# A change to a kernel

A Trainium2 kernel in raw Bass for eight cores. Each change is traced through the code before it is run; then its result is given, and at the end why.

## The inputs

From the reference program:

~~~python
D_MODEL = 1024
BATCH = 1
SEQ = 16384
DEPTH = 1
HEAD_DIM = 64
ATTN_GROUPS = ((128, 1), (512, 4), (2048, 16))
HEADS_PER_GROUP = 4
N_ATTN_HEADS = HEADS_PER_GROUP * len(ATTN_GROUPS)
ATTN_WIDTH = N_ATTN_HEADS * HEAD_DIM
ATTN_OUT_WIDTH = HEADS_PER_GROUP * HEAD_DIM
POOL_WINDOWS = (2, 4, 8, 16)
POOL_GROUP_WIDTH = D_MODEL // 16
POOL_WIDTH = POOL_GROUP_WIDTH * len(POOL_WINDOWS)
N_BRANCHES = 2
IN_WIDTH = 3 * ATTN_WIDTH + POOL_WIDTH + N_BRANCHES * D_MODEL
FFN_HIDDEN = -(-8 * D_MODEL // (3 * 256)) * 256
ROPE_THETA = 10000.0
EPS = 1e-6
NEG_INF = -1e30
kernel_name = "hybrid_dilated_attn_pool_gated_swiglu"
def setup_inputs(seed: int = 0) -> dict:
    key = jax.random.key(seed)
    ks = jax.random.split(key, 13)
    f32 = jnp.float32
    def w(k, shape, fan_in):
        return jax.random.normal(k, shape, f32) * (fan_in ** -0.5)
    def gain(k, n):
        return 1.0 + 0.1 * jax.random.normal(k, (DEPTH, n), f32)
    return {
        "x": jax.random.normal(ks[0], (BATCH, SEQ, D_MODEL), f32),
        "g_pre_mix": gain(ks[1], D_MODEL),
        "w_in": w(ks[2], (DEPTH, D_MODEL, IN_WIDTH), D_MODEL),
        "w_pool_mix": w(ks[3], (DEPTH, len(POOL_WINDOWS), POOL_GROUP_WIDTH, POOL_GROUP_WIDTH), POOL_GROUP_WIDTH),
        "pool_scale": gain(ks[4], POOL_WIDTH),
        "w_proj_attn": w(ks[5], (DEPTH, ATTN_OUT_WIDTH, D_MODEL), ATTN_OUT_WIDTH),
        "w_proj_pool": w(ks[6], (DEPTH, POOL_WIDTH, D_MODEL), POOL_WIDTH),
        "w_out": w(ks[7], (DEPTH, D_MODEL, D_MODEL), D_MODEL),
        "g_post_mix": gain(ks[8], D_MODEL),
        "g_pre_ffn": gain(ks[9], D_MODEL),
        "w_gate_up": w(ks[10], (DEPTH, D_MODEL, 2 * FFN_HIDDEN), D_MODEL),
        "w_down": w(ks[11], (DEPTH, FFN_HIDDEN, D_MODEL), FFN_HIDDEN),
        "g_post_ffn": gain(ks[12], D_MODEL),
    }
~~~

## The kernel

This version passes the check below. Parts that the changes do not touch are left out, as marked.

~~~python
import numpy as np
import concourse.bass as bass
import concourse.mybir as mybir
from concourse.bass_utils import run_bass_kernel_spmd
F32 = mybir.dt.float32
BF16 = mybir.dt.bfloat16
AF = mybir.ActivationFunctionType
ALU = mybir.AluOpType
NCORES = 8
S = 16384
D = 1024
T = S // NCORES
NT = T // 128
HT = 2048
FF = 2816
NJ = FF // 128
EPS = 1e-6
KB = 1024
DEBUG_TAPS = False
class Ev:
    __slots__ = ("sem", "val")
    def __init__(self, sem, val):
        self.sem = sem
        self.val = val
class Eng:
    def __init__(self, name):
        self.name = name
        self.ops = []
        self.meta = []
        self.sem = None
        self.count = 0
        self.seen = {}
# ... lines 33 to 46 left out
    def op(self, fn, waits=(), signal=True):
        self.wait(*waits)
        if signal:
            self.count += 1
            sem, val = self.sem, self.count
            self.meta.append(("inc", id(sem), 1))
            self.ops.append(lambda e, fn=fn, sem=sem: fn(e).then_inc(sem, 1))
            return Ev(sem, val)
        self.ops.append(lambda e, fn=fn: fn(e))
        return None
    def last(self):
        return Ev(self.sem, self.count) if self.count else None
    def dma(self, out, in_, dsem, waits=(), **kw):
        self.wait(*waits)
        dsem.count += 16
        sem = dsem.sem
        self.meta.append(("inc", id(sem), 16))
        self.ops.append(lambda e, out=out, in_=in_, sem=sem, kw=kw: e.dma_start(out=out, in_=in_, **kw).then_inc(sem, 16))
        return Ev(sem, dsem.count)
class DSem:
    def __init__(self, sem):
        self.sem = sem
        self.count = 0
class Prog:
# ... lines 71 to 83 left out
    def new_sem(self, name):
        cm = self.nc.semaphore(name)
        h = cm.__enter__()
        self._ctx.append(cm)
        return h
    def dsem(self, name):
        return DSem(self.new_sem(name))
    def sb(self, name, shape, dtype, off):
        esz = 2 if dtype == BF16 else 4
        n = 1
        for s_ in shape[1:]:
            n *= s_
        assert off % 32 == 0, (name, off)
        assert off + n * esz <= ARENA_BYTES, (name, off, n * esz)
        self.nsb += 1
        return self.nc.alloc_sbuf_tensor_at("%s_%d" % (name, self.nsb), list(shape), dtype, offset=ARENA_BASE + off)
    def barrier(self):
        evs = [e.last() for e in self.cengs]
        for e in self.engs:
            e.wait(*evs)
# ... lines 104 to 130 left out
            def _(e):
                for f in self.pe.ops:
                    f(e)
            @block.scalar
            def _(e):
                for f in self.act.ops:
                    f(e)
            @block.vector
            def _(e):
                for f in self.dve.ops:
                    f(e)
            @block.gpsimd
            def _(e):
                for f in self.pool.ops:
                    f(e)
            @block.sync
            def _(e):
                for f in self.sp.ops:
                    f(e)
        for cm in reversed(self._ctx):
            cm.__exit__(None, None, None)
ARENA_BASE = 18432
ARENA_BYTES = 229376 - ARENA_BASE
class Ring:
    def __init__(self, items):
        self.items = list(items)
        self.free = [None] * len(self.items)
        self.i = 0
    def get(self):
        k = self.i % len(self.items)
        self.i += 1
        return k, self.items[k], self.free[k]
    def release(self, k, ev):
        self.free[k] = ev
def build_program(taps=(), stop_after=None):
    nc = bass.Bass("TRN2", target_bir_lowering=False)
    def din(name, shape, dt=F32):
        return nc.dram_tensor(name, list(shape), dt, kind="ExternalInput").ap()
# ... lines 169 to 189 left out
    out_d = nc.dram_tensor("out", [T, D], F32, kind="ExternalOutput").ap()
    x1s_d = nc.dram_tensor("x1s", [T, D], F32, kind="Internal").ap()
    tap_d = {}
    for name, shape, dt in taps:
        tap_d[name] = nc.dram_tensor("tap_" + name, list(shape), dt, kind="ExternalOutput").ap()
    P = Prog(nc)
    pe, act, dve, pool, sp = P.pe, P.act, P.dve, P.pool, P.sp
    d_tap = P.dsem("d_tap")
    def tap(name, ap):
        if name not in tap_d:
            return
        P.barrier()
        nd = len(tap_d[name].shape)
        idx = tuple(slice(None) for _ in range(nd))
        evt = sp.dma(tap_d[name][idx], ap, d_tap)
        for e_ in P.engs:
            e_.wait(evt)
    def finish():
        P.barrier()
        P.run()
        pscm.__exit__(None, None, None)
        return nc
    pscm = nc.psum_tensor("ps", [128, 8, 512], F32)
# ... lines 213 to 215 left out
    def take(nbytes):
        nonlocal o
        r = o
        o += (nbytes + 63) // 64 * 64
        return r
# ... lines 221 to 236 left out
    R_HT = take(32 * KB)
    R_K = take(35328)
    R_Q = take(24 * KB)
    R_V = take(36480)
    R_W = take(24 * KB)
    R_WS = take(8 * KB)
    R_ST = take(17 * KB)
    R_ZT = take(8 * KB)
    R_YP = take(8 * KB)
    R_PT = take(4 * KB)
    R_END = o
# ... lines 248 to 252 left out
    KOFF = [1920, 1536, 0]
    qT = P.sb("qT", [128, 6, 2048], BF16, R_Q)
    R_X = R_V + 8 * KB
    v_part = [(0, 16, P.sb("vA0", [128, 16, 4, 64], BF16, R_V)), (16, 48, P.sb("vA1", [128, 32, 4, 64], BF16, R_X)),
              (48, 69, P.sb("vA2", [128, 21, 4, 64], BF16, R_X + 16512))]
    def v_blk(blk):
        for lo, hi, t in v_part:
            if lo <= blk < hi:
                return t[:, blk - lo, :, :]
# ... lines 262 to 273 left out
    def wload(group, out, in_, waits=()):
        if group not in wld_sem:
            wld_sem[group] = P.dsem("d_w_" + group)
        wld_ev[group] = pool.dma(out, in_, wld_sem[group], waits=list(waits))
    def load_wk(g):
        for c in (6 + 2 * g, 7 + 2 * g):
            wload("wk%d" % g, wqk[:, c, :, :], wk_d[c - 6])
    def load_wv(g):
        wload("wv%d" % g, wvr[:, 2 - g, :, :], wv_d[g])
    def load_wq(g):
        for c in (2 * g, 2 * g + 1):
            wload("wq%d" % g, wqk[:, c, :, :], wq_d[c])
# ... lines 286 to 289 left out
    def rstd_chain(ev_ss, col):
        if rstd_mode["act"]:
            e1 = act.op(lambda e: e.activation(out=msA[:, col:col + 1], in_=ssA[:, col:col + 1], func=AF.Sqrt, scale=1.0 / D, bias=EPS), waits=[ev_ss])
            return dve.op(lambda e: e.reciprocal(out=rsA[:, col:col + 1], in_=msA[:, col:col + 1]), waits=[e1])
        e1 = pool.op(lambda e: e.tensor_scalar(out=msA[:, col:col + 1], in0=ssA[:, col:col + 1], scalar1=1.0 / D, scalar2=EPS,
                                               op0=ALU.mult, op1=ALU.add), waits=[ev_ss])
        e2 = pool.op(lambda e: e.tensor_tensor(out=rsA[:, col:col + 1], in0=msA[:, col:col + 1], in1=nhalf[:, :], op=ALU.pow), waits=[e1])
        return e2
    NXB = 10
# ... lines 299 to 304 left out
    def sq_accum(in_ap, col, waits, jl=None, st=None):
        jl = junks if jl is None else jl
        st = junk_st if st is None else st
        k = st["i"] % 2
        st["i"] += 1
        ev = act.op(lambda e: e.activation(out=jl[k][:, :], in_=in_ap, func=AF.Square, accum_out=ssA[:, col:col + 1]),
                    waits=list(waits) + [st["ev"][k]])
        st["ev"][k] = ev
        return ev
# ... lines 314 to 318 left out
    hTc = P.sb("hTc", [128, 8, 512], BF16, R_Q + 16 * KB)
    hTd = P.sb("hTd", [128, 8, 128], BF16, R_X + 14 * KB)
    str_pe = {}
    ev_hc = {}
    NTH = HT // 128
    hTf = P.sb("hTf", [128, 8, 1024], F32, R_HT)
    xld, xcol, xss, xrs, xsc, hev = {}, {}, {}, {}, {}, {}
    def x_buf(i):
        n = i - NTH
        if n < 0:
            return i % NXB, xst[i % NXB][:, :].rearrange("p (a b) -> p a b", a=2)
        if 4 <= n < 8:
            return NXB + n - 4, hTf[:, 2 * (n - 4):2 * (n - 4) + 2, 512:1024]
        return n % 4, xst[n % 4][:, :].rearrange("p (a b) -> p a b", a=2)
    def x_load(i):
        xb, buf = x_buf(i)
        src = xh[i * 128:(i + 1) * 128, :] if i < NTH else xo[(i - NTH) * 128:(i - NTH + 1) * 128, :]
        xld[i] = sp.dma(buf, src.rearrange("p (a b) -> p a b", a=2), d_x[xb], waits=[xst_free[xb]])
    def t_sq(i):
        col = xcol[i] = ss_col[0] % 48
        ss_col[0] += 1
        jk = junk_st["i"] % 2
        junk_st["i"] += 1
        ev = act.op(lambda e: e.activation(out=junks[jk][:, :].rearrange("p (a b) -> p a b", a=2), in_=x_buf(i)[1], func=AF.Square,
                                           accum_out=ssA[:, col:col + 1]), waits=[xld[i], junk_st["ev"][jk]])
        junk_st["ev"][jk] = ev
        if i < NTH:
            xrs[i] = rstd_chain(ev, col)
        else:
            xss[i] = act.op(lambda e: e.activation(out=msA[:, col:col + 1], in_=ssA[:, col:col + 1], func=AF.Sqrt, scale=1.0 / D, bias=EPS), waits=[ev])
    def t_rc(i):
        col = xcol[i]
        xrs[i] = dve.op(lambda e: e.reciprocal(out=rsA[:, col:col + 1], in_=msA[:, col:col + 1]), waits=[xss[i]])
    def t_xs(i, on_act):
        xb, buf = x_buf(i)
        b3, col = i % 3, xcol[i]
        dst = xsb[b3][:, :].rearrange("p (a b) -> p a b", a=2)
        if on_act:
            ev = act.op(lambda e: e.activation(out=dst, in_=buf, func=AF.Copy, scale=rsA[:, col:col + 1]), waits=[xrs[i], xsb_free[b3]])
        else:
            ev = dve.op(lambda e: e.tensor_scalar(out=dst, in0=buf, scalar1=rsA[:, col:col + 1], scalar2=None, op0=ALU.mult),
                        waits=[xrs[i], xsb_free[b3]])
        xst_free[xb] = ev
        xsc[i] = ev
# ... lines 363 to 381 left out
    def t_hc(i):
        c0, c1 = i % 8 * 128, 128 * (i % 4) + 32 * (i // 4)
        ev_hc[i] = act.op(lambda e: e.activation(out=hTc[:, :, c1:c1 + 32], in_=hTs[:, :, c0 + 96:c0 + 128], func=AF.Copy), waits=[hev[i]])
    pj_ring = Ring([2, 3, 4, 5, 6, 7])
    def proj_fm(wfn, rhsfn, n, extra_waits=()):
        k_, bank, fr = pj_ring.get()
        pe.wait(fr, bank_free[bank], *extra_waits)
        ev = None
        for k in range(8):
            ev = pe.op(lambda e, k=k: e.matmul(ps[:, bank, 0:n], lhsT=wfn(k), rhs=rhsfn(k), start=(k == 0), stop=(k == 7)),
                       signal=(k == 7))
        return k_, bank, ev
    RS = R_V + 8 * KB
    cs = [P.sb("cs%d" % i, [128, 2, 512], F32, off) for i, off in enumerate((RS, RS + 4 * KB, R_V, R_V + 4 * KB))]
    qb_t = [P.sb("qb%d" % i, [128, 512], BF16, RS + 8 * KB + i * KB) for i in range(2)]
    t1_t = [P.sb("t1_%d" % i, [128, 512], F32, RS + 10 * KB + i * 2 * KB) for i in range(2)]
    assert RS + 16 * KB <= R_X + 16512
    t2_t = [P.sb("t2b_%d" % i, [128, 512], F32, R_WS + 4 * KB + i * 2 * KB) for i in range(2)]
    d_cs = [P.dsem("d_cs%d" % i) for i in range(4)]
    cs_free = [None] * 4
    cs_left = [0] * 4
    def load_tables(b, col0, nuse):
        assert cs_left[b] == 0
        cs_left[b] = nuse
        sp.dma(cs[b][:, 0, :], cos_d[:, col0:col0 + 512], d_cs[b], waits=[cs_free[b]])
        return b, sp.dma(cs[b][:, 1, :], sin_d[:, col0:col0 + 512], d_cs[b])
    DIL = (1, 4, 16)
    def q_dst(c, b):
        g = c // 2
        if g == 0:
            return qT[:, c, b * 512:(b + 1) * 512]
        n = 512 // DIL[g]
        return qT[:, c, :].rearrange("p (r L) -> p r L", r=DIL[g])[:, :, b * n:(b + 1) * n]
    def k_dst(g, pr, e0, n):
        return kT[g][:, pr, e0 - KOFF[g]:e0 - KOFF[g] + n]
# ... lines 417 to 427 left out
        def form(t):
            return t.rearrange("p (r j) -> p r j", r=16) if g == -3 else t
        def tab_ap(j):
            return cs[csb][:, j, :].rearrange("p (r j) -> p r j", r=16)[:, :, 24:32] if g == -3 else cs[csb][:, j, t0:t0 + n]
# ... lines 432 to 452 left out
    def rope_unit(chunk, src, n, g, tab, dst, waits, t0=0):
        u = rope_state["u"]
        rope_state["u"] += 1
        ub = u % 2
        k_, bank, ev = proj_fm(lambda k: wqk[:, chunk, k, :], lambda k: src[:, k, :], n, waits)
        ev_qb = act.op(lambda e: e.activation(out=qb_t[ub][:, 0:n], in_=ps[:, bank, 0:n], func=AF.Copy),
                       waits=[ev, rope_state["qb_free"][ub]])
        rope_flush()
        rope_state["pending"] = (ub, n, g, bank, k_, ev, ev_qb, tab[0], t0, tab[1], dst)
    sw_tiles = [(R_V, R_V + 4 * KB), (R_END, R_ZT + 6 * KB), (R_WS + 4 * KB, R_V + 6 * KB), (RS + 8 * KB, RS + 12 * KB)]
    t12_t = [P.sb("t12_%d" % i, [128, 2, 512], F32, o12) for i, (o12, _) in enumerate(sw_tiles)]
    t2s_t = [P.sb("t2s_%d" % i, [128, 512], F32, o2) for i, (_, o2) in enumerate(sw_tiles)]
# ... lines 465 to 508 left out
    def blk_idx(g, s_, m):
        if g == 0:
            return 48 if m == 0 else 31 + m
        if g == 1:
            return 49 + s_ if m == 0 else 16 + 4 * s_ + (m - 1)
        return 53 + s_ if m == 0 else s_
    def k_stream(q, pr):
        c0 = q % 2 * 512
        dst = kT[2][:, pr, 512 * q:512 * q + 512].rearrange("p (r L) -> p r L", r=4)
        rope_unit(10 + pr, hTs[:, :, c0:c0 + 512], 512, -1, tab_h[q], dst, [wld_ev["wk2"], [hev[t] for t in range(4 * q, 4 * q + 4)]])
        str_pe[("k", q)] = pe.last()
    def v_stream(r):
        c0 = r % 8 * 128
        v_block(wvr, 2, lambda k: hTs[:, k, c0:c0 + 128], blk_idx(2, r, 0), extra_waits=[wld_ev["wv2"], hev[r]], evac="act" if r % 4 == 0 else "dve")
        str_pe[r] = pe.last()
    def k_halo(g, pr):
        if g:
            dst = kT[1][:, pr, 0:512].rearrange("p (s L) -> p s L", s=4)
            rope_unit(8 + pr, hTc, 512, -2, tab_n, dst, [wld_ev["wk1"], ev_hc[NTH - 1]])
        else:
            rope_unit(6 + pr, hTd, 128, -3, tab_n, kT[0][:, pr, 0:128], [wld_ev["wk0"], ev_hd])
    def v_halo(g, r, evac):
        fn = (lambda k: hTc[:, k, 128 * r:128 * r + 128]) if g else (lambda k: hTd[:, k, :])
        v_block(wvr, g, fn, blk_idx(g, r, 0), extra_waits=[wld_ev["wv%d" % g], ev_hc[NTH - 1], ev_hd], evac=evac)
# ... lines 533 to 600 left out
    def u_halo(c):
        k_, bank, ev = proj_fm(lambda k: wu_t[c][:, k, :], lambda k: hTu[:, k, :], 16, [wld_ev["wu"], ev_hu])
        ev2 = dve.op(lambda e: e.tensor_copy(out=uh[:, c, :], in_=ps[:, bank, 0:16]), waits=[ev])
        pj_ring.release(k_, ev2)
        bank_free[bank] = ev2
    L = 2064
    LH = 1040
# ... lines 608 to 611 left out
    Z0 = P.sb("Z0", [128, 512], F32, R_ZT + 4 * KB)
    assert R_ST + 8256 + 8320 <= R_ZT and RS + 14 * KB + 2056 <= R_X + 16512
    zT = P.sb("zT", [128, 2, 2048], BF16, R_ZT)
    ypool = zT
    ev_X = [[], []]
    def u_unit(c, b):
        k_, bank, ev = proj_fm(lambda k: wu_t[c][:, k, :], lambda k: hT[:, k, b * 512:(b + 1) * 512], 512)
        ev2 = act.op(lambda e: e.activation(out=Xc[c][:, 16 + b * 512:16 + (b + 1) * 512], in_=ps[:, bank, 0:512], func=AF.Copy),
                     waits=[ev])
        pj_ring.release(k_, ev2)
        bank_free[bank] = ev2
        ev_X[c].append(ev2)
    ev_wz = [None, None]
    def pool_mean(c, p0, S, X, t0, n, ev):
        p1 = p0 + 64
        ev = dve.op(lambda e: e.scalar_tensor_tensor(out=zT[p0:p1, c, t0:t0 + n], in0=S, scalar=invw[p0:p1, c:c + 1],
                                                     in1=X[p0:p1, t0 + 16:t0 + 16 + n], op0=ALU.mult, op1=ALU.subtract), waits=[ev])
        if t0 == 0:
            ev = dve.op(lambda e: e.tensor_tensor(out=S[:, 0:16], in0=S[:, 0:16], in1=invc[p0:p1, c, :], op=ALU.mult), waits=[ev])
            ev = dve.op(lambda e: e.tensor_tensor(out=zT[p0:p1, c, 0:16], in0=S[:, 0:16], in1=X[p0:p1, 16:32], op=ALU.subtract), waits=[ev])
        ev_wz[c] = ev
    def window_c0(q):
        X, t0, st = Xc[0], 512 * q, {}
        def y1():
            st[0] = dve.op(lambda e: e.tensor_tensor(out=Y0[:, :], in0=X[:, t0 + 14:t0 + 528], in1=X[:, t0 + 13:t0 + 527], op=ALU.add),
                           waits=ev_X[0] + [ev_wz[0], xst_free[2:4]])
        def z1():
            st[1] = dve.op(lambda e: e.tensor_tensor(out=Z0[64:128, :], in0=Y0[64:128, 2:514], in1=Y0[64:128, 0:512], op=ALU.add), waits=[st[0]])
        return [y1, z1, lambda: pool_mean(0, 0, Y0[0:64, 2:514], X, t0, 512, st[1]), lambda: pool_mean(0, 64, Z0[64:128, :], X, t0, 512, st[1])]
    def window_c1(hh):
        X, t0, st = Xc[1], 1024 * hh, {}
        def y1():
            st[0] = dve.op(lambda e: e.tensor_tensor(out=Y1[:, 1:LH], in0=X[:, t0 + 1:t0 + LH], in1=X[:, t0:t0 + LH - 1], op=ALU.add),
                           waits=ev_X[1] + [ev_wz[0], ev_wz[1]])
        def z1():
            st[1] = dve.op(lambda e: e.tensor_tensor(out=Z1[:, 3:LH], in0=Y1[:, 3:LH], in1=Y1[:, 1:LH - 2], op=ALU.add), waits=[st[0]])
        def y2():
            st[2] = dve.op(lambda e: e.tensor_tensor(out=Y1[:, 7:LH], in0=Z1[:, 7:LH], in1=Z1[:, 3:LH - 4], op=ALU.add), waits=[st[1]])
        def z2():
            st[3] = dve.op(lambda e: e.tensor_tensor(out=Z1[64:128, 15:LH], in0=Y1[64:128, 15:LH], in1=Y1[64:128, 7:LH - 8], op=ALU.add), waits=[st[2]])
        return [y1, z1, y2, z2, lambda: pool_mean(1, 0, Y1[0:64, 16:LH], X, t0, 1024, st[3]), lambda: pool_mean(1, 64, Z1[64:128, 16:LH], X, t0, 1024, st[3])]
# ... lines 653 to 673 left out
                    own_tick(1)
                for r in range(4):
                    v_halo(1, r, "dve")
                    if r == 1:
                        rope_flush()
                    if r % 2:
                        own_tick(1)
            if b == 0 and n == 5:
                for pr in range(2):
                    k_halo(0, pr)
                v_halo(0, 0, "dve")
                for c2 in range(2):
                    wload("wu", wu_t[c2][:, :, :], wu_d[c2])
            if b == 1 and n == 5:
                for c2 in range(2):
                    u_halo(c2)
                wload("masks", masks[:, :, :], masks_d[:, :, :])
                for g in range(4):
                    c, hf = g // 2, g % 2
                    wload("wmix", wmixb[64 * hf:64 * hf + 64, c, 64 * hf:64 * hf + 64], wmix_d[g, :, :], waits=[ev_ms4])
            if b == 1 and n == 11:
                act.wait(pe.last())
                dve.wait(pe.last(), act.last())
                for c2 in range(2):
                    ev_X[c2].append(dve.op(lambda e, c2=c2: e.tensor_copy(out=Xc[c2][:, 0:16], in_=uh[:, c2, :])))
            if b > 1 and n % 3 == 2:
                u_unit(b - 2, n // 3)
            if 0 <= 12 * (b - 2) + n - 6 < 8:
                c0_steps[12 * (b - 2) + n - 6]()
    assert own_k == [7, 15]
    ev_qk = pe.last()
    act.wait(sw_free[:2])
    ev_rope = [ev_qk, dve.last(), pool.last(), ev_const]
    def v_own(g, s_, m, evac="act"):
        if g == 0:
            cols = slice((m - 1) * 128, m * 128)
        elif g == 1:
            cols = slice(512 * (m - 1) + s_, 512 * m, 4)
        else:
            cols = slice(s_, 2048, 16)
        v_block(wvr, g, lambda k: hT[:, k, cols], blk_idx(g, s_, m), evac=evac)
    def pool_mix(c, b):
        k_, bank, fr = pj_ring.get()
        ev = pe.op(lambda e: e.matmul(ps[:, bank, 0:512], lhsT=wmixb[:, c, :], rhs=zT[:, c, b * 512:(b + 1) * 512], start=True, stop=True),
                   waits=[fr, bank_free[bank], wld_ev["wmix"], ev_wz[c]])
        ev2 = act.op(lambda e: e.activation(out=ypool[:, c, b * 512:(b + 1) * 512], in_=ps[:, bank, 0:512], func=AF.Copy,
                                            scale=pscale[:, c:c + 1]), waits=[ev])
        pj_ring.release(k_, ev2)
        bank_free[bank] = ev2
    acc = P.sb("acc", [128, 2, 2, 2048], F32, R_W)
    PT = [P.sb("PT%d" % i, [128, 2, 512], BF16, off) for i, off in enumerate((R_END, R_END + 2 * KB, R_X + 6 * KB, R_YP))]
    pt_free = [None] * 4
    def pt_slot(u):
        k = (u + 2) % 3
        return k if u < 18 or k < 2 else 3
    s_ring = Ring([(0, 1), (2, 3)])
    o_ring = Ring([4, 5])
    pj_ring = Ring([6, 7])
    dve.wait(wld_ev["masks"])
    def kcol(g, s_, slot, prev):
        m = 0 if prev else 1
        if g == 0:
            kb = 4 * s_ + slot + m
            return slice(kb * 128, (kb + 1) * 128), blk_idx(0, 0, kb)
        if g == 1:
            kb = slot + m
            return slice(512 * kb + s_, 512 * (kb + 1), 4) if kb else slice(128 * s_, 128 * (s_ + 1)), blk_idx(1, s_, kb)
        r = 4 * s_ + slot
        return slice(128 * r, 128 * (r + 1)) if prev else slice(2048 + r, 4096, 16), blk_idx(2, r, m)
    def att_scores(u):
        g, s_, half, pr = units[u]
        ks, (b0, b1), frS = s_ring.get()
        pe.wait(frS, bank_free[b0], bank_free[b1], rope_ev[2 * g + pr], rope_ev[6 + 2 * g + pr])
        for sl in range(2):
            slot = 2 * half + sl
            qs = slice((4 * s_ + slot) * 128, (4 * s_ + slot + 1) * 128)
            for prev in range(2):
                kc, _ = kcol(g, s_, slot, prev)
                col = slice((2 * prev + sl) * 128, (2 * prev + sl + 1) * 128)
                for hf in range(2):
                    ev = pe.op(lambda e, hf=hf, bank=(b0, b1)[hf], qs=qs, kc=kc, col=col: e.matmul(
                        ps[:, bank, col], lhsT=kT[g][64 * hf:64 * hf + 64, pr, kc], rhs=qT[64 * hf:64 * hf + 64, 2 * g + pr, qs], start=True, stop=True),
                        signal=(sl == 1 and prev == 1 and hf == 1))
        k3 = pt_slot(u)
        ev_e = act.op(lambda e: e.activation(out=PT[k3][:, :, :], in_=ps[:, b0:b0 + 2, :], func=AF.Exp, scale=0.125), waits=[ev, pt_free[k3]])
        s_ring.release(ks, ev_e)
        bank_free[b0] = ev_e
        bank_free[b1] = ev_e
        mv = 2 if g == 2 else ((3 if g else 1) if half == 0 and (g or s_ == 0) else 0)
        att_ev[u] = dve.op(lambda e: e.tensor_tensor(out=PT[k3][:, :, :], in0=PT[k3][:, :, :], in1=masks[:, mv, :].unsqueeze(1).to_broadcast([128, 2, 512]),
                                                     op=ALU.mult), waits=[ev_e])
    def att_apply(u):
        g, s_, half, pr = units[u]
        k3 = pt_slot(u)
        ko, bank, frO = o_ring.get()
        pe.wait(frO, bank_free[bank], att_ev[u])
        for sl in range(2):
            for prev in (1, 0):
                _, blk = kcol(g, s_, 2 * half + sl, prev)
                col = slice((2 * prev + sl) * 128, (2 * prev + sl + 1) * 128)
                for hf in range(2):
                    pe.op(lambda e, hf=hf, sl=sl, prev=prev, blk=blk, col=col: e.matmul(
                        ps[64 * hf:64 * hf + 64, bank, sl * 128:(sl + 1) * 128], lhsT=v_blk(blk)[:, 2 * pr + hf, :], rhs=PT[k3][:, hf, col],
                        start=(prev == 1), stop=(prev == 0)), signal=False)
        for prev in (1, 0):
            for hf in range(2):
                ev = pe.op(lambda e, hf=hf, prev=prev: e.matmul(
                    ps[64 * hf:64 * hf + 64, bank, 256:512], lhsT=onesb[:, :], rhs=PT[k3][:, hf, 256 * prev:256 * (prev + 1)],
                    start=(prev == 1), stop=(prev == 0)), signal=(prev == 0 and hf == 1))
        pt_free[k3] = ev
        src = ps[:, bank, :].rearrange("p (n t) -> p n t", n=2)
        if g == 0:
            t0 = s_ * 512 + half * 256
            dst = acc[:, :, pr, t0:t0 + 256]
        elif g == 1:
            dst = acc[:, :, pr, s_ + 1024 * half:1024 * (half + 1):4]
        else:
            src = ps[:, bank, :].rearrange("p (n r a) -> p n r a", n=2, r=2)
            r0 = 4 * s_ + 2 * half
            dst = acc[:, :, pr, :].rearrange("p n (a r) -> p n r a", r=16)[:, :, r0:r0 + 2, :]
        if g == 2 and u in (6, 10, 14, 15):
            ev2 = dve.op(lambda e: e.tensor_copy(out=dst, in_=src), waits=[ev])
            acc0.append(ev2)
        elif g == 2:
            ev2 = act.op(lambda e: e.activation(out=dst, in_=src, func=AF.Copy), waits=[ev] + (ev_rope if u == 0 else []))
            acc0[0] = ev2
        else:
            ev2 = dve.op(lambda e: e.tensor_tensor(out=dst, in0=src, in1=dst, op=ALU.add), waits=[ev, acc0])
            if g == 0 and half:
                acc_ev[(pr, s_)] = ev2
        o_ring.release(ko, ev2)
        bank_free[bank] = ev2
    units = [(g, s_, half, pr) for g in (2, 1, 0) for s_ in range(4) for half in range(2) for pr in range(2)]
    att_ev = {}
    acc0 = [None]
    acc_ev = {}
    oT2 = P.sb("oT2", [128, 2, 2048], BF16, R_Q + 16 * KB)
    ev_oT = {}
    norm_ev = {}
    def norm_inv(b):
        tok = slice(b * 512, (b + 1) * 512)
        ev_ln = act.op(lambda e: e.activation(out=acc[:, 1, :, tok], in_=acc[:, 1, :, tok], func=AF.Ln), waits=[acc_ev[(0, b)], acc_ev[(1, b)]])
        norm_ev[b] = act.op(lambda e: e.activation(out=acc[:, 1, :, tok], in_=acc[:, 1, :, tok], func=AF.Exp, scale=-1.0), waits=[ev_ln])
    def norm_mul(b):
        tok = slice(b * 512, (b + 1) * 512)
        ev_oT[b] = dve.op(lambda e: e.tensor_tensor(out=oT2[:, :, tok], in0=acc[:, 0, :, tok], in1=acc[:, 1, :, tok], op=ALU.mult),
                          waits=[norm_ev[b], acc_ev[(0, b)], acc_ev[(1, b)], ev_q2])
    wpa = P.sb("wpa", [128, 2, D], BF16, R_V)
    wpp = P.sb("wpp", [128, 2, D], BF16, R_V + 4 * KB)
    wgs = [P.sb("wgs%d" % i, [128, 2, 8, 128], BF16, R_ST + 8 * KB + i * 4 * KB) for i in range(2)]
    d_wm2 = P.dsem("d_wm2")
    d_wg = [P.dsem("d_wg%d" % i) for i in range(2)]
    c1_steps = dict(zip((5, 6, 7, 9, 10, 11, 13, 14, 15, 18, 21, 24), window_c1(0) + window_c1(1)))
    v_list = [(2, n, 1) for n in range(16)] + [(1, n // 4, 1 + n % 4) for n in range(16)] + [(0, 0, 1 + n) for n in range(16)]
    nv = 0
    napp = 0
    ev_gate = []
    def gate_mm():
        n = len(ev_gate)
        h, k, bank = n // 8, n % 8, 6 + n // 8
        if k == 0:
            pe.wait(bank_free[bank], wg_ev[0])
        ev_gate.append(pe.op(lambda e: e.matmul(ps[:, bank, :], lhsT=wgs[0][:, h, k, :], rhs=hT[:, k, 0:512], start=(k == 0), stop=(k == 7)), signal=(k == 7)))
    for u in range(-1, len(units) + 2):
        if u == 2:
            act.wait(*ev_rope)
        if 0 <= u < len(units):
            att_scores(u)
            if u == 15:
                ev_q2 = pe.last()
        while nv < min(len(v_list), u + 4):
            v_own(*v_list[nv], evac="act")
            nv += 1
        if u == 1:
            dve.wait(*ev_rope)
        if 1 <= u < 5:
            for f in c0_steps[6 + 2 * u:8 + 2 * u]:
                f()
        if 17 <= u < 21:
            pool_mix(0, u - 17)
        if u in c1_steps:
            c1_steps[u]()
        if 27 <= u < 31:
            pool_mix(1, u - 27)
            ev_yp = act.last()
        for _ in range({45: 3, 46: 3, 47: 3, 48: 4, 49: 3}.get(u, 0)):
            gate_mm()
        if napp <= u - 2:
            att_apply(napp)
            if napp == 15:
                ev_g2 = pe.last()
            napp += 1
        if u == 32:
            wg_ev = [pool.dma(wgs[i][:, :, :, :], wg_d[i], d_wg[i], waits=[ev_wz[1]]) for i in range(2)]
            pool.dma(wpa[:, :, :], wpa_d[:, :, :], d_wm2, waits=[ev_g2])
            ev_wp = pool.dma(wpp[:, :, :], wpp_d[:, :, :], d_wm2)
        if u in (38, 42, 47):
            norm_inv((u - 38) // 4)
        if u in (40, 44, 49):
            norm_mul((u - 40) // 4)
    norm_inv(3)
    norm_mul(3)
    assert nv == len(v_list) and len(ev_oT) == 4
    tap("hT", hT[:, :, :])
    tap("qT", qT[:, :, :])
    tap("acc", acc[:, :, :, :])
    tap("ypool", ypool[:, :, :])
    if stop_after == "attn":
        return finish()
    mT = P.sb("mT", [128, 8, 2048], BF16, R_K)
    sga = [P.sb("sga%d" % i, [128, 512], F32, R_V + 20 * KB + i * 2 * KB) for i in range(2)]
    sgp = [P.sb("sgp%d" % i, [128, 512], F32, R_V + 24 * KB + i * 2 * KB) for i in range(2)]
    m1 = [P.sb("m1_%d" % i, [128, 512], F32, R_ST + i * 2 * KB) for i in range(2)]
    m2 = [P.sb("m2_%d" % i, [128, 512], F32, R_ST + 4 * KB + i * 2 * KB) for i in range(2)]
    wout = P.sb("wout", [128, 8, D], BF16, R_W)
    gpost = P.sb("gpost", [128, D], F32, R_W + 16 * KB)
    wg_free = [None, None]
    d_wo = P.dsem("d_wo")
    mring = Ring([(6, 7, 0, 1), (2, 3, 4, 5)])
    sg_free = [None, None]
    m_free = [None, None]
    ev_mT = {}
    mu = 0
    for c in range(8):
        wb = c % 2
        ev_wg = wg_ev[c]
        if 1 <= c < 7:
            wg_ev.append(pool.dma(wgs[(c + 1) % 2][:, :, :, :], wg_d[c + 1], d_wg[(c + 1) % 2], waits=[wg_free[(c + 1) % 2]]))
        if c == 1:
            pool.wait(*ev_oT.values())
            for k in range(8):
                ev_wo = pool.dma(wout[:, k, :], wout_d[:, k, :], d_wo)
            ev_gp = sp.dma(gpost[:, :], gpost_d[:, :], P.dsem("d_gpost"), waits=list(ev_oT.values()))
        for b in range(4):
            ub = mu % 2
            mu += 1
            km, (b1, b2, b3, b4), frm = mring.get()
            tok = slice(b * 512, (b + 1) * 512)
            pe.wait(frm, bank_free[b1], bank_free[b2], bank_free[b3], bank_free[b4], ev_wg, ev_wp, ev_yp)
            if mu == 1:
                e1, e2 = ev_gate[7], ev_gate[15]
            else:
                for k in range(8):
                    e1 = pe.op(lambda e, k=k, wb=wb, b1=b1, tok=tok: e.matmul(ps[:, b1, :], lhsT=wgs[wb][:, 0, k, :], rhs=hT[:, k, tok], start=(k == 0), stop=(k == 7)),
                               signal=(k == 7))
                for k in range(8):
                    e2 = pe.op(lambda e, k=k, wb=wb, b2=b2, tok=tok: e.matmul(ps[:, b2, :], lhsT=wgs[wb][:, 1, k, :], rhs=hT[:, k, tok], start=(k == 0), stop=(k == 7)),
                               signal=(k == 7))
            pe.wait(ev_oT[b])
            for p_ in range(2):
                e3 = pe.op(lambda e, p_=p_, c=c, b3=b3, tok=tok: e.matmul(ps[:, b3, :], lhsT=wpa[:, p_, c * 128:(c + 1) * 128], rhs=oT2[:, p_, tok],
                                                                          start=(p_ == 0), stop=(p_ == 1)), signal=(p_ == 1))
            for j in range(2):
                e4 = pe.op(lambda e, j=j, c=c, b4=b4, tok=tok: e.matmul(ps[:, b4, :], lhsT=wpp[:, j, c * 128:(c + 1) * 128], rhs=ypool[:, j, tok],
                                                                        start=(j == 0), stop=(j == 1)), signal=(j == 1))
            if b == 3:
                wg_free[wb] = e2
            ea = act.op(lambda e, ub=ub, b1=b1: e.activation(out=sga[ub][:, :], in_=ps[:, b1, :], func=AF.Sigmoid), waits=[e1, sg_free[ub]])
            eb = act.op(lambda e, ub=ub, b2=b2: e.activation(out=sgp[ub][:, :], in_=ps[:, b2, :], func=AF.Sigmoid), waits=[e2])
            em1 = dve.op(lambda e, ub=ub, b3=b3: e.tensor_tensor(out=m1[ub][:, :], in0=ps[:, b3, :], in1=sga[ub][:, :], op=ALU.mult), waits=[ea, e3, m_free[ub]])
            em2 = dve.op(lambda e, ub=ub, b4=b4: e.tensor_tensor(out=m2[ub][:, :], in0=ps[:, b4, :], in1=sgp[ub][:, :], op=ALU.mult), waits=[eb, e4])
            sg_free[ub] = em2
            mring.release(km, em2)
            for bb in (b1, b2, b3, b4):
                bank_free[bb] = em2
            eo = pool.op(lambda e, ub=ub, c=c, tok=tok: e.tensor_tensor(out=mT[:, c, tok], in0=m1[ub][:, :], in1=m2[ub][:, :], op=ALU.add), waits=[em1, em2])
            m_free[ub] = eo
            ev_mT[b] = eo
    ev_merge = [pe.last(), pool.last()]
    tap("mT", mT[:, :, :])
    if stop_after == "merge":
        return finish()
    wdn = P.sb("wdn", [128, NJ, D], BF16, R_Q + 10 * KB)
    assert R_Q + 54 * KB <= R_W and R_K + 44 * KB <= R_Q + 10 * KB
    gfin = P.sb("gfin", [128, D], F32, R_W + 20 * KB)
    xin = [P.sb("xin%d" % i, [128, D], F32, R_ST + i * 4 * KB) for i in range(4)]
    x1b = [P.sb("x1b0", [128, D], F32, R_PT), P.sb("x1b1", [128, D], F32, R_WS), P.sb("x1b2", [128, D], F32, R_WS + 4 * KB)]
    tb = [P.sb("tb%d" % i, [128, D], F32, R_ZT + i * 4 * KB) for i in range(2)] + [P.sb("tb2", [128, D], F32, R_Q + 54 * KB)]
    assert R_Q + 58 * KB <= R_W
    xs2 = [P.sb("xs2_%d" % i, [128, D], BF16, R_YP + i * 2 * KB) for i in range(2)]
    junks2 = [P.sb("junk2_%d" % i, [128, D], BF16, R_YP + 4 * KB + i * 2 * KB) for i in range(2)]
    junk_st2 = {"i": 0, "ev": [None, None]}
    d_xi = [P.dsem("d_xi%d" % i) for i in range(4)]
    d_x1o = [P.dsem("d_x1o%d" % i) for i in range(3)]
    xin_free = [None, None, None, None]
    x1b_free = [None, None, None]
    tb_free = [None, None, None]
    xs2_free = [None, None]
    pair_ring = Ring([(2, 3), (4, 5), (6, 7)])
    tr_ring2 = Ring([0, 1])
    def pair_ap(pr_):
        return ps[:, pr_[0]:pr_[0] + 2, :].rearrange("p a b -> p (a b)")
    x1_store_ev = {}
    h2_ev = {}
    def wout_stage1(i):
        b = i % 4
        ev_x = sp.dma(xin[b][:, :], xo[i * 128:(i + 1) * 128, :], d_xi[b], waits=[xin_free[b]] + ev_merge)
        kp, pr_, frp = pair_ring.get()
        pe.wait(frp, bank_free[pr_[0]], bank_free[pr_[1]], ev_wo, ev_mT[i // 4])
        ev = None
        for hf in range(2):
            for k in range(8):
                ev = pe.op(lambda e, k=k, hf=hf, pr_=pr_: e.matmul(ps[:, pr_[0] + hf, :], lhsT=mT[:, k, i * 128:(i + 1) * 128], rhs=wout[:, k, hf * 512:(hf + 1) * 512],
                                                                  start=(k == 0), stop=(k == 7)), signal=(k == 7 and hf == 1))
        return (i, b, kp, pr_, ev, ev_x)
    def norm_part(pr_, ev_mm, col, gvec, ev_g, b):
        yap = pair_ap(pr_)
        ev_sq = sq_accum(yap, col, [ev_mm], junks2, junk_st2)
        ev_rs = rstd_chain(ev_sq, col)
        ev_t = dve.op(lambda e: e.scalar_tensor_tensor(out=tb[b][:, :], in0=yap, scalar=rsA[:, col:col + 1], in1=gvec[:, :], op0=ALU.mult, op1=ALU.mult),
                      waits=[ev_rs, tb_free[b], ev_g])
        return ev_t
    def add_part(ev_t, xres, ev_xres, outbuf, out_free, b):
        ev_o = pool.op(lambda e: e.tensor_tensor(out=outbuf[:, :], in0=tb[b][:, :], in1=xres[:, :], op=ALU.add), waits=[ev_t, ev_xres, out_free])
        tb_free[b] = ev_o
        return ev_o
    def norm_res(pr_, ev_mm, col, gvec, ev_g, xres, ev_xres, outbuf, out_free, b):
        ev_t = norm_part(pr_, ev_mm, col, gvec, ev_g, b)
        ev_o = add_part(ev_t, xres, ev_xres, outbuf, out_free, b)
        return ev_t, ev_o
    def wout_stage2a(st):
        (i, b, kp, pr_, ev_mm, ev_x) = st
        col = ss_col[0] % 48
        ss_col[0] += 1
        ev_t = norm_part(pr_, ev_mm, col, gpost, ev_gp, i % 3)
        pair_ring.release(kp, ev_t)
        bank_free[pr_[0]] = ev_t
        bank_free[pr_[1]] = ev_t
        return (i, b, ev_t, ev_x)
    def wout_stage2add(st):
        (i, b, ev_t, ev_x) = st
        xb = i % 3
        ev_o = add_part(ev_t, xin[b], ev_x, x1b[xb], x1b_free[xb], i % 3)
        xin_free[b] = ev_o
        ev_st = sp.dma(x1s_d[i * 128:(i + 1) * 128, :], x1b[xb][:, :], d_x1o[xb], waits=[ev_o])
        x1_store_ev[i] = ev_st
        return (i, xb, ev_o, ev_st)
    def wout_stage2b1(st):
        (i, b, ev_o, ev_st) = st
        col2 = ss_col[0] % 48
        ss_col[0] += 1
        ev_sq = sq_accum(x1b[b][:, :], col2, [ev_o], junks2, junk_st2)
        ev_rs = rstd_chain(ev_sq, col2)
        return (i, b, ev_st, col2, ev_rs)
    def wout_stage2b2(st):
        (i, b, ev_st, col2, ev_rs) = st
        b2 = i % 2
        ev_xs = dve.op(lambda e: e.tensor_scalar(out=xs2[b2][:, :], in0=x1b[b][:, :], scalar1=rsA[:, col2:col2 + 1], scalar2=None, op0=ALU.mult),
                       waits=[ev_rs, xs2_free[b2]])
        x1b_free[b] = [ev_xs, ev_st]
        return (i, b2, ev_xs)
    def wout_stage2tr(st):
        (i, b2, ev_xs) = st
        k_, bank, fr = tr_ring2.get()
        psb = ps[:, bank, :].bitcast(BF16).rearrange("p (k t) -> p k t", k=8)
        pe.wait(ev_xs, fr, bank_free[bank])
        ev_tr = None
        for k in range(8):
            ev_tr = pe.op(lambda e, k=k: e.transpose(out=psb[:, k, :], in_=xs2[b2][:, k * 128:(k + 1) * 128], identity=ident[:, :]), signal=(k == 7))
        xs2_free[b2] = ev_tr
        ev_ev = dve.op(lambda e: e.tensor_tensor(out=hT[:, :, i * 128:(i + 1) * 128], in0=psb, in1=gffn[:, :].unsqueeze(2).to_broadcast([128, 8, 128]), op=ALU.mult),
                       waits=[ev_tr])
        tr_ring2.release(k_, ev_ev)
        bank_free[bank] = ev_ev
        h2_ev[i] = ev_ev
    wgu_boot = [P.sb("wgub%d" % i, [128, 2, 8, 128], BF16, R_Q + i * 4 * KB) for i in range(2)]
    d_gub = [P.dsem("d_gub%d" % i) for i in range(2)]
    boot_ev = [pool.dma(wgu_boot[i][:, :, :, :], wgu_d[i], d_gub[i]) for i in range(2)]
    d_wd = P.dsem("d_wd")
    ev_gf = sp.dma(gfin[:, :], gfin_d[:, :], P.dsem("d_gfin"))
    st1, st2, st3, st4, st5 = {}, {}, {}, {}, {}
    def wout_step(it):
        if it < NT:
            st1[it] = wout_stage1(it)
        if 0 <= it - 3 < NT:
            st3[it - 3] = wout_stage2add(st2[it - 3])
        rstd_mode["act"] = it - 4 < 12
        if 0 <= it - 4 < NT:
            st4[it - 4] = wout_stage2b1(st3[it - 4])
        rstd_mode["act"] = it - 1 < 15
        if 0 <= it - 1 < NT:
            st2[it - 1] = wout_stage2a(st1[it - 1])
        rstd_mode["act"] = False
        if 0 <= it - 5 < NT:
            st5[it - 5] = wout_stage2b2(st4[it - 5])
        if 0 <= it - 6 < NT:
            wout_stage2tr(st5[it - 6])
    for it in range(NT):
        wout_step(it)
    ev_wout = pe.last()
    ffT = P.sb("ffT", [128, NJ, 1024], BF16, R_K)
    wgu = [P.sb("wgu%d" % i, [128, 2, 8, 128], BF16, R_W + i * 4 * KB) for i in range(3)]
    sa = [P.sb("sa%d" % i, [128, 512], F32, R_W + 12 * KB + i * 2 * KB) for i in range(2)]
    d_gu = [P.dsem("d_gu%d" % i) for i in range(3)]
    gu_free = [None, None, None]
    sa_free = [None, None]
    d_x1i = [P.dsem("d_x1i%d" % i) for i in range(2)]
    d_out = [P.dsem("d_out%d" % i) for i in range(2)]
    obuf = x1b
    ab_ring = Ring([(4, 5), (6, 7)])
    pair_ring2 = Ring([(0, 1), (2, 3)])
    out_evs = []
    fu = 0
    gl = 0
    loads = [(hf, j) for hf in range(2) for j in range(NJ)]
    ld_ev = {}
    def issue_gu(idx):
        hf, j = loads[idx]
        b = idx % 3
        ld_ev[idx] = pool.dma(wgu[b][:, :, :, :], wgu_d[j], d_gu[b], waits=[gu_free[b], ev_wout])
    ld_ev[0], ld_ev[1] = boot_ev
    def last_tile(pr_, evh, xres, ev_x, b):
# ... lines 1086 to 1103 left out
    def wgu_buf(idx):
        return wgu_boot[idx] if idx < 2 else wgu[idx % 3]
# ... lines 1106 to 1179 left out
def _rope_tables():
# ... lines 1181 to 1189 left out
    C = np.ascontiguousarray(cos[:, i].T)
    Sn = np.ascontiguousarray((sin[:, i] * sgn[None, :]).T)
    return C, Sn
_PROG_CACHE = {}
# ... lines 1194 to 1198 left out
    def chunks(wcols, n):
        nc_ = wcols.shape[1] // n
        return np.ascontiguousarray(wcols.reshape(8, 128, nc_, n).transpose(2, 1, 0, 3))
# ... lines 1202 to 1217 left out
    def fm(g):
        return np.ascontiguousarray(np.asarray(g, f).reshape(8, 128).T)
# ... lines 1220 to 1256 left out
        m.update(xh=np.ascontiguousarray(xh_), xo=np.ascontiguousarray(xo), masks=masks, cpk=np.concatenate([gpre, gffn, pscale, invw, invc.reshape(128, 32)], axis=1),
                 cost=np.ascontiguousarray(tab[0]), sint=np.ascontiguousarray(tab[1]))
        in_maps.append(m)
    return in_maps
def kernel(x, g_pre_mix, w_in, w_pool_mix, pool_scale, w_proj_attn, w_proj_pool, w_out,
           g_post_mix, g_pre_ffn, w_gate_up, w_down, g_post_ffn):
    in_maps = _host_inputs(x, g_pre_mix, w_in, w_pool_mix, pool_scale, w_proj_attn, w_proj_pool, w_out,
                           g_post_mix, g_pre_ffn, w_gate_up, w_down, g_post_ffn)
    nc = build_program()
    res = run_bass_kernel_spmd(nc, in_maps, core_ids=list(range(NCORES)))
    out = np.concatenate([np.asarray(r["out"], np.float32) for r in res.results], axis=0)
    return out.reshape(1, S, D)
~~~

## The check

Each version is built for the chip and then run in the instruction-level simulator with its race detector on. The run must end, and the outputs must be finite and agree with the reference within bounds. A version can fail by a data race, a semaphore race, a deadlock, NaN or inf, wrong values, a read of memory that it has not written, or a refusal by the build. The simulator fills memory that was never written with NaN and refuses most reads of bytes that still belong to an earlier tile.

## Change 1, to the kernel above

~~~diff
--- before.py
+++ after.py
@@ -871,7 +871,7 @@
             norm_inv((u - 38) // 4)
         if u in (40, 44, 49):
             norm_mul((u - 40) // 4)
-    norm_inv(3)
+    norm_ev[3] = dve.op(lambda e: e.reciprocal(out=acc[:, 1, :, 1536:2048], in_=acc[:, 1, :, 1536:2048]), waits=[acc_ev[(0, 3)], acc_ev[(1, 3)]])
     norm_mul(3)
     assert nv == len(v_list) and len(ev_oT) == 4
     tap("hT", hT[:, :, :])
@@ -881,8 +881,8 @@
     if stop_after == "attn":
         return finish()
     mT = P.sb("mT", [128, 8, 2048], BF16, R_K)
-    sga = [P.sb("sga%d" % i, [128, 512], F32, R_V + 20 * KB + i * 2 * KB) for i in range(2)]
-    sgp = [P.sb("sgp%d" % i, [128, 512], F32, R_V + 24 * KB + i * 2 * KB) for i in range(2)]
+    sga = [P.sb("sga%d" % i, [128, 512], F32, R_X + i * 2 * KB) for i in range(2)]
+    sgp = [P.sb("sgp%d" % i, [128, 512], F32, R_X + 4 * KB + i * 2 * KB) for i in range(2)]
     m1 = [P.sb("m1_%d" % i, [128, 512], F32, R_ST + i * 2 * KB) for i in range(2)]
     m2 = [P.sb("m2_%d" % i, [128, 512], F32, R_ST + 4 * KB + i * 2 * KB) for i in range(2)]
     wout = P.sb("wout", [128, 8, D], BF16, R_W)
~~~

### Trace

1. The diff by hunk.
   - Hunk 1 replaces `norm_inv(3)` (ACT Ln, then ACT Exp, on `acc[:, 1, :, 1536:2048]`) with one DVE `reciprocal` on the same bytes. `norm_ev[3]` becomes a DVE event. Two ACT ops go, with ACT's waits on `acc_ev[(0, 3)]` and `acc_ev[(1, 3)]`.
   - Hunk 2 moves `sga` from R_V+20K..24K to R_X..R_X+4K, and `sgp` from R_V+24K..28K to R_X+4K..8K. R_X is R_V+8K.

2. Is the new operand legal? `acc` is F32 in SBUF, with one input and one output of shape [128, 2, 512]. VectorE supports reciprocal in fp32. Input and output are the same bytes exactly, not shifted, so the two-port overlap hazard for partly overlapping operands does not arise. `acc[:, 1]` holds the softmax denominators, and 1/x equals exp(-ln x) mathematically. `norm_mul(3)` then multiplies `acc[:, 0]` by it, as before.

3. Are the denominators final when it reads? Block 3 covers tokens 1536..2047. For g=0, s_=3 the units are u=44..47: 44 and 45 have half 0, 46 and 47 have half 1. `acc_ev[(pr, s_)] = ev2` is recorded at 46 and 47, and the DVE queue is strict FIFO, so the half-0 adds precede them. The reciprocal waits on both events. A VectorE read-after-write needs a semaphore wait, and `waits=[acc_ev[(0, 3)], acc_ev[(1, 3)]]` is printed. `norm_mul(3)` waits on `norm_ev[3]`. The body of `wait` is left out, but earlier DVE chains pass their events in the same form.

4. Does ACT still touch these bytes? `norm_inv(2)` at u=47 covers tokens 1024..1535, which are disjoint. ACT's g=2 writes into `acc` finished before the DVE adds, which wait on `acc0`. No ACT op on block 3 remains.

5. Which orders did ACT lose? The next ACT op is `ea` at mu=1, writing `sga[0]`. It waits on `e1 = ev_gate[7]` and `sg_free[0]` = None. Gate counts are 3 at u=45, 6 at 46, 9 at 47, so `ev_gate[7]` is issued at u=47, before `att_apply(45)`, `(46)` and `(47)`. At the old address (R_X+12K) lie V blocks 40..47 of `vA1` (512 bytes each from block 16), read by late g=0 applies. The removed waits had guarded that. The question is whether the new address has the same late readers.

6. New bytes: R_X..R_X+8K hold blocks 16..31. `blk_idx` gives g=1, m>=1: 16+4*s_+(m-1), so 16..31. g=0 uses 31+m = 32..47 and 48; g=2 uses 0..15 and 53 up. Readers of 16..31 are therefore applies of u=16..31 only, the last issued at loop u=33. Matmuls complete in program order, so `ev_gate[7]` implies those reads are done. `eb` waits on `ev_gate[15]`: 13 gates by u=48 and 16 by 49, also later than 33.

7. Other tenants of R_X..R_X+8K. `PT[2]` is at R_X+6K, 2K long, exactly `sgp[1]`. `pt_slot` returns 2 only for u<18 with u%3==0, last at u=15; at u=18 it gives 3. Its last PE read is `att_apply(15)`, at loop u=17. `cs[0]` and `cs[1]` belong to the rope phase, which ACT closed with `act.wait(*ev_rope)` at u=2. `wpp` spans R_V+4K..8K: 2*1024*2 = 4096 bytes, ending at R_X. `hTd` starts at R_X+14K. No overlap with a live buffer.

8. PSUM with ACT running earlier: `ea` reads bank 6 after gate 7, while PE writes bank 7; late applies use banks 4 and 5, read by DVE. `eb` reads bank 7 after gate 15. Unit mu=2 takes banks 2..5 after `bank_free`. No shared bank.

9. Reads of `sga` and `sgp`: `em1` waits on `ea`, `em2` on `eb`. Reuse is gated by `sg_free[ub] = em2`, which follows `em1` on the same FIFO queue. At mu=2, `sga[1]` waits on an `e1` issued after every apply.

10. Later overwriters: `wdn` spans R_Q+10K..54K, that is R_V-14K..R_V+30K, covering old and new places alike. Its DMA lines are left out. The wout matmuls wait on `ev_mT`, whose Pool adds wait on `em1` and `em2`, so `ev_wout` or `ev_merge` covers the new reads as well. Which event the load uses is not shown.

11. Deadlock? The reciprocal waits only on earlier DVE events; `norm_mul(3)` adds `ev_q2`, an old PE event. The `wout` and `gpost` loads over `acc` wait on all `ev_oT`, so they also follow the reciprocal. No cycle.

12. Weighing: no fault found. The riskiest access is the early ACT write of `sga[0]` under `ev_gate[7]`; the `blk_idx` line confines those bytes to g=1, whose readers ended at loop u=33. The residual doubt is the unseen `wdn` load. The forecast is a pass.

Verdict before the run: it passes the check (chance of passing: 92 in 100).

### Result

The version passed the check.

## Why change 1 passed

A near version failed with a data race:

~~~text
RaceCondition: Single-core race (core 0)
WRITE(sga0_80_122) without proper synchronization with prior op READ(vA1_19_61) which is PE instruction #2346, but this WRITE is only synchronized with PE instructions through #2344.
Prior Instruction I-2811 :  PE Matmult out=[dt.float32@ps_set+2560:[[4096, 64], [1, 128]]] in=[dt.bfloat16@PT3_73_115_set+256:[[1024, 128], [1, 128]], dt.bfloat16@vA1_19_61_set+7040:[[8192, 128], [1, 64]]] start_tensor_calc=True stop_tensor_calc=False tile_size=(128, 64) tile_position=(0, 0) 
[cut]
~~~

From that version to this one:

~~~diff
--- before.py
+++ after.py
@@ -882,6 +882,6 @@
         return finish()
     mT = P.sb("mT", [128, 8, 2048], BF16, R_K)
-    sga = [P.sb("sga%d" % i, [128, 512], F32, R_V + 20 * KB + i * 2 * KB) for i in range(2)]
-    sgp = [P.sb("sgp%d" % i, [128, 512], F32, R_V + 24 * KB + i * 2 * KB) for i in range(2)]
+    sga = [P.sb("sga%d" % i, [128, 512], F32, R_X + i * 2 * KB) for i in range(2)]
+    sgp = [P.sb("sgp%d" % i, [128, 512], F32, R_X + 4 * KB + i * 2 * KB) for i in range(2)]
     m1 = [P.sb("m1_%d" % i, [128, 512], F32, R_ST + i * 2 * KB) for i in range(2)]
     m2 = [P.sb("m2_%d" % i, [128, 512], F32, R_ST + 4 * KB + i * 2 * KB) for i in range(2)]
~~~

It holds because `ea`, the first write of `sga[0]`, now lands on bytes whose readers have long finished.

In both versions block 3 is inverted on DVE, so ACT no longer waits for `acc_ev[(0, 3)]` and `acc_ev[(1, 3)]` before the merge. What remains is `e1 = ev_gate[7]`. The `u` loop issues the eighth gate matmul at u=47, before `att_apply(45)`.

In the near version `sga0` sat at R_X+12K..14K, which is `vA1` blocks 40..43. The message's reader offset 7040, at 256 elements a block, is block 43, head index 2. With `PT3` and bank 5 (offset 2560), it is the first matmul of `att_apply(45)`. The write is covered only through PE #2344 and the reader is #2346, which fits gate 7, gate 8, then that matmul.

The passing version puts `sga` and `sgp` at R_X..R_X+8K, `vA1` blocks 16..31. `return 49 + s_ if m == 0 else 16 + 4 * s_ + (m - 1)` gives these to g=1 only, last read by `att_apply(31)` at u=33. `PT[2]` on the same bytes is last read by `att_apply(15)`. The Trainium skill's TensorE page states that matmuls complete in program order, so gate 7 covers both. The rule that the write must be ordered after the read comes from the message.

On a chip. No chip run of this version is shown, and a pass in the simulator leaves that open.

The trace in hindsight. The forecast was right. Steps 5 and 6 decided it: step 5 found the lost ACT ordering and the readers at the old address, which the near run confirms, and step 6 showed that the new bytes have no late reader. 

Step 3 leaned on the left-out body of `wait`, and step 10 left the `wdn` load open because its DMA lines are not printed. Step 7's claim of no live overlap also could not check the left-out buffer placements. The pass settles these doubts for the simulator only.

To carry over. When an op moves off an engine, list the waits that engine loses and find the last readers of every buffer it writes next. A moved scratch buffer is safe if the waits that remain already follow the last reader and the last writer of its new bytes, and the later overwriters of those bytes wait for its own reads and writes.
